# A change to a kernel

A Trainium2 kernel in raw Bass. Each change is traced through the code before it is run; then its result is given, and at the end why.

## The inputs

From the reference program:

~~~python
D_MODEL = 1024
BATCH = 1
SEQ = 512
DEPTH = 2
CHUNK = 64
N_META = 16
Q_BLOCK = 128
EPS = 1e-5
N_A_LAYERS = DEPTH // 2
N_B_LAYERS = DEPTH - N_A_LAYERS
DIFF_HEAD_DIM = 64
DIFF_HEADS = D_MODEL // (2 * DIFF_HEAD_DIM)
DIFF_V_DIM = 2 * DIFF_HEAD_DIM
ROPE_THETA = 500000.0
ROT_DIM = DIFF_HEAD_DIM // 4
MLA_HEADS = D_MODEL // 64
MLA_NOPE = 64
MLA_ROPE = 32
MLA_V = 64
Q_LORA = 3 * D_MODEL // 8
KV_LORA = D_MODEL // 4
MLA_ROPE_THETA = 10000.0
D_FF = 128 * ((8 * D_MODEL // 3 + 127) // 128)
CONV_W = 3
DEPTH_2 = 1
CONV_WIDTH = D_MODEL
CONV_K = 3
HEAD_DIM = 64
N_Q_HEADS = 8
N_KV_HEADS = 2
GQA_GROUP = N_Q_HEADS // N_KV_HEADS
WINDOW = 128
BLOCK = WINDOW
ROPE_THETA_2 = 10000.0
Q_WIDTH = N_Q_HEADS * HEAD_DIM
KV_WIDTH = N_KV_HEADS * HEAD_DIM
D_FF_2 = 2816
FFN_CONV_K = 3
IN_SIZES = (CONV_WIDTH, CONV_WIDTH, CONV_WIDTH, Q_WIDTH, KV_WIDTH, KV_WIDTH, D_MODEL, D_MODEL)
IN_WIDTH = sum(IN_SIZES)
IN_SPLITS = tuple(int(c) for c in np.cumsum(IN_SIZES)[:-1])
def setup_inputs(seed=0):
    out = dict(first_inputs(seed))
    for name, value in second_inputs(seed + 1).items():
        if name != "x":
            out[name + "_2"] = value
    return out
def setup_inputs(seed=0):
    import zlib
    import numpy as np
    out = dict(_drawn_inputs(seed))
    spreads = {}
    factors = {'kv_norm': 8.0,
     'kv_a_norm': 8.0,
     'b_attn_norm': 8.0,
     'b_q_a_norm': 8.0,
     'ffn_conv_b': 7.058,
     'norm_mix_w_2': 2.924,
     'b_attn_out_2': 44.136,
     'sinks_2': 43.346,
     'norm_ffn_w_2': 13.546,
     'ffn_conv_b_2': 18.775,
     'norm_final_w_2': 8.3,
     'b_in_2': 3.637}
    for name, (base, spread) in spreads.items():
        noise = np.random.default_rng([zlib.crc32(name.encode()), seed]).standard_normal(out[name].shape)
        drawn = base * np.exp(spread * noise) if base else spread * noise
        out[name] = __import__('jax').numpy.asarray(drawn.astype(out[name].dtype))
    for name, factor in factors.items():
        out[name] = (out[name] * factor).astype(out[name].dtype)
    return out
~~~

## The kernel

This version passes the check below. Parts that the changes do not touch are left out, as marked.

~~~python
from collections import namedtuple
from contextlib import ExitStack
import numpy as np
import concourse.bass as bass
from concourse import mybir
F32 = mybir.dt.float32
F32R = mybir.dt.float32r
I32 = mybir.dt.int32
ALU = mybir.AluOpType
ACT = mybir.ActivationFunctionType
AX = mybir.AxisListType
P = 128
# ... lines 13 to 29 left out
HB = 8
HW = HB * P
# ... lines 32 to 37 left out
J_WO = J_A + 4 * HEADS_A
J_F0 = J_WO + KD
FFN_HALVES = sum(2 * g + KD for g in GROUPS)
J_DD = J_F0 + FFN_HALVES
J_B = J_DD + 6
J_P = J_B + KKV
J_BO = J_P + PAIRS
J_F1 = J_BO + KD
J_C = J_F1 + FFN_HALVES
J_CO = J_C + TILES_C
J_AO = J_CO + KD
J_MX = J_AO + KD // 2
J_F2 = J_MX + KD
HALVES = J_F2 + FFN_HALVES
TL_WO = 0
TL_F0 = TL_WO + KD
TL_DD = TL_F0 + FFN_HALVES
TL_BO = TL_DD + 6
TL_F1 = TL_BO + KD
TL_C = TL_F1 + FFN_HALVES
TL_CO = TL_C + TILES_C
TL_AO = TL_CO + KD
TL_MX = TL_AO + KD
TL_F2 = TL_MX + KD
PAR_SIZES = (("a_attn_norm", 8), ("ffn_norm0", 8), ("kv_norm", 8), ("b_attn_norm", 8), ("ffn_norm1", 8),
             ("final_norm", 8), ("norm_mix", 8), ("norm_ffn2", 8), ("final_norm2", 8), ("a_sub", 1),
             ("kv_a", KKV), ("q_a", KQ), ("conv0", 3 * FF), ("convb0", FF), ("conv1", 3 * FF), ("convb1", FF),
             ("conv2", 3 * FF), ("convb2", FF), ("conv_mix", 3 * KD), ("b_in", TILES_C), ("b_attn_out", 8),
             ("sinks", 8), ("lam", 4 * 64))
PAR, NPAR = {}, 0
for _name, _n in PAR_SIZES:
    PAR[_name] = NPAR
    NPAR += _n
N_A, N_SUB, N_F0, N_DD, N_KV, N_KQ, N_BO, N_FIN1, N_MIX, N_F2, N_FIN2 = 0, 1, 9, 10, 11, 12, 13, 14, 15, 16, 17
ACC = {N_F0: 1, N_DD: 10, N_KV: 19, N_KQ: 20, N_BO: 22, N_FIN1: 31, N_MIX: 40, N_F2: 49, N_FIN2: 58}
SQ = {N_A: 0, N_SUB: 8, N_F0: 16, N_DD: 24, N_KV: 32, N_KQ: 34, N_BO: 37, N_FIN1: 45, N_MIX: 53, N_F2: 61, N_FIN2: 69}
X_A, X_F0, X_KV, X_CKV, X_CQ, X_F1, X_C, X_AO, X_F2 = 0, 8, 16, 24, 26, 29, 37, 45, 49
G_WO, G_F0, G_DQ, G_BO, G_F1, G_CO, G_MX, G_F2 = 0, 8, 30, 38, 46, 68, 76, 84
Down = namedtuple("Down", "s j tl T g0")
FAST_LAYERS = (0, 2)
FAST_GROUPS = (0, 1)
FAST_PAIRS = KD // 2
def down_phases():
    found = {}
    for layer, (j, tl, T, g0) in enumerate(((J_F0, TL_F0, T1, G_F0), (J_F1, TL_F1, T2, G_F1), (J_F2, TL_F2, T2, G_F2))):
        for n, g in enumerate(GROUPS):
            j, tl = j + 2 * g, tl + 2 * g
            if layer in FAST_LAYERS and n in FAST_GROUPS:
                found[layer, n] = Down(len(found), j, tl, T, g0)
            j, tl, g0 = j + KD, tl + KD, g0 + g
    return found
# ... lines 89 to 97 stand in the diff
    return (j + 2 * len([d for d in DOWNS.values() if d.j < j])) % 4
def chunk_slot(d, p, c):
    return (2 * ring(d.j) + 7 * p + c) % 8
def after_down(j):
    return j - KD in [d.j for d in DOWNS.values()]
SWAP8 = [i + 8 if i < 8 else i - 8 if i < 16 else i for i in range(32)]
SWAP16 = [(i + 16) % 32 for i in range(32)]
TWO_PI_A = 6.28125
TWO_PI_B = 0.0019350051879882812
TWO_PI_C = float(2 * np.pi - TWO_PI_A - TWO_PI_B)
ROUND = 12582912.0
def rotary_tables():
    pos = np.arange(T1, dtype=np.float32)
    tabs = np.zeros((4, P, T1), np.float32)
    tabs[0] = 1.0
    inv = (1.0 / (np.float32(500000.0) ** (np.arange(8, dtype=np.float32) / 8))).astype(np.float32)
    for block in (0, 64):
        for i in range(8):
            ang = pos * inv[i]
            for row, sign in ((block + i, -1.0), (block + 8 + i, 1.0)):
                tabs[0, row], tabs[1, row] = np.cos(ang), sign * np.sin(ang)
    inv = (1.0 / (np.float32(10000.0) ** (np.arange(16, dtype=np.float32) / 16))).astype(np.float32)
    for i in range(16):
        ang = pos * inv[i]
        for block in range(0, P, ROPE):
            for row, sign in ((block + i, -1.0), (block + 16 + i, 1.0)):
                tabs[2, row], tabs[3, row] = np.cos(ang), sign * np.sin(ang)
    tabs[0:2] *= np.float32(64.0 ** -0.25)
    tabs[2:4] *= np.float32(96.0 ** -0.25)
    return tabs
def shape_constants():
    c = np.zeros((P, 3 * P + 2), np.float32)
    c[:, 0:P] = np.eye(P)
    q, k = np.arange(P)[:, None], np.arange(P)[None, :]
    c[:, P:2 * P] = np.where(k > q, 0.0, NEG)
    c[:, 2 * P:3 * P] = np.where(k <= q, 0.0, NEG)
    inv = (np.float32(10000.0) ** (-np.arange(0, 64, 2, dtype=np.float32) / 64)).astype(np.float32)
    for p in range(P):
        n = p % 64
        c[p, 3 * P] = inv[16 * (n // 32) + n % 16]
        c[p, 3 * P + 1] = -1.0 if n % 32 < 16 else 1.0
    return c
UNIT_COLS = (528, 400, 272, 144, 128)
HEAD_KEYS = 512 - UNIT_COLS[1]
PIECES = [("k", 0), ("r", 0), ("q", 0), ("q", 1), ("k", 1)]
for _h in range(1, HEADS_B - 3):
    if _h % 2:
        PIECES += [("q", (_h + 3) // 2)]
        if _h % 4 == 1 and _h < HEADS_B - 4:
            PIECES += [("r", (_h + 3) // 4)]
    else:
# ... lines 149 to 160 left out
def wait(eng, semaphore, value):
    if not isinstance(value, int) or value > 0:
        eng.wait_ge(semaphore, value)
def program(nc, x_t, stream, params, positions, out):
    tabs_dram = nc.inline_tensor(rotary_tables(), "rotary_tables").ap()
    consts_dram = nc.inline_tensor(shape_constants(), "shape_constants").ap()
    with ExitStack() as ctx:
# ... lines 168 to 171 left out
        w_raw = sb("w_raw", [P, 4, HW])
        w_hi = sb("w_hi", [P, 4, HW], F32R)
        w_lo = sb("w_lo", [P, 4, HW], F32R)
# ... lines 175 to 185 left out
        r = sb("r", [P, T1])
        sq = sb("sq", [P, 2, T1])
        SCRATCH = 15680
        scratch = sb("scratch", [P, SCRATCH])
        scratch_at = nc.sbuf_base - 4 * SCRATCH
        ident = cst[:, 0:P]
        at = [0]
        def carve(n):
            at[0] += n
            assert at[0] <= SCRATCH
            return scratch[:, at[0] - n:at[0]]
        k_buf = carve(2 * T1).rearrange("p (a t) -> p a t", a=2)
        q_buf = carve(2 * T1).rearrange("p (a t) -> p a t", a=2)
        vt_buf = carve(T1)
        v_tok = carve(2 * 512).rearrange("p (a n) -> p a n", a=2)
        v_meta = carve(2 * P).rearrange("p (a n) -> p a n", a=2)
        o_buf = carve(KD * T1).rearrange("p (k t) -> p k t", k=KD)
        prob = carve(4 * T1).rearrange("p (a m t) -> p a m t", a=2, m=2)
        pt = carve(2 * 512).rearrange("p (a n) -> p a n", a=2)
        pt_meta = carve(2 * P).rearrange("p (a n) -> p a n", a=2)
        cos_r = carve(T1)
        sin_r = carve(T1)
        cos_t = carve(T1)
        sin_t = carve(T1)
        swapped = carve(T1)
        at_tables_end = at[0]
        at[0] = 0
        k_b = carve(4 * T1).rearrange("p (a t) -> p a t", a=4)
        q_b = carve(4 * T1).rearrange("p (a t) -> p a t", a=4)
        v_rest = carve(3 * D).rearrange("p (b n) -> p b n", b=3)
        v_meta_b = carve(D)
        o_b = carve(2 * T1).rearrange("p (a t) -> p a t", a=2)
        at_latent = at[0]
        pt_four, pt_mid, pt_rest = carve(640), carve(512), carve(768)
        pt_b = [pt_four, pt_mid, pt_rest[:, 0:384], pt_rest[:, 512:768], pt_rest[:, 384:512]]
        rot_b = carve(T1)
        at[0] = at_latent
        latent = carve(5 * T1).rearrange("p (k t) -> p k t", k=5)
        at[0] = at_tables_end
        prob_b = [carve(P)]
        at_prob = at[0]
        prob_b = [carve(n) for n in UNIT_COLS[:4]] + prob_b
        at[0] = at_prob
        r_lat = carve(T1)
        w_krope = swapped[:, 0:KD * ROPE].rearrange("p (b n) -> p b n", b=KD)
        v_last = sq[:, :, :].rearrange("p a t -> p (a t)")[:, 0:D]
        def v_block(b):
            return v_rest[:, b, :] if b < 3 else v_last if b == 3 else v_meta_b
        at[0] = 0
        a_pad = carve(T1 + 2)
        conv = carve(T1)
# ... lines 237 to 243 stand in the diff
        form_at = scratch_at + 4 * at[0]
        carve(2 * 4 * 3 * (T1 // 2))
        form_hi, form_lo = [nc.alloc_sbuf_tensor_at(f"form_{part}", [P, 4, 3, T1 // 2], F32R,
                                                    offset=form_at + n * 4 * 12 * (T1 // 2))
                            for n, part in enumerate(("hi", "lo"))]
        w_flat = w_raw[:, :, :].rearrange("p a n -> p (a n)")
        chunks_hi = w_hi[:, :, :].rearrange("p a (b n) -> p (a b) n", b=2)
        chunks_lo = w_lo[:, :, :].rearrange("p a (b n) -> p (a b) n", b=2)
        at[0] = 0
        y_val = carve(2 * T2).rearrange("p (a t) -> p a t", a=2)
        cc_val = carve(T2)
        cx_val = carve(T2)
        cb_val = carve(T2)
        mix_pad = carve(T2 + 2)
        mix_conv = carve(T2)
        mix_val = carve(T2)
        merged = (mix_val, mix_conv)
        o2 = carve(4 * T2).rearrange("p (g t) -> p g t", g=4)
        at_gates = at[0]
        k2 = carve(2 * T2).rearrange("p (g t) -> p g t", g=2)
        q2 = carve(4 * T2).rearrange("p (g t) -> p g t", g=4)
        vt2 = carve(T2)
        v2 = carve(T2).rearrange("p (b n) -> p b n", b=4)
        prob2 = carve(4 * 256).rearrange("p (i k) -> p i k", i=4)
        pt2 = carve(2 * 512).rearrange("p (b n) -> p b n", b=2)
        cos2 = carve(T2)
        sin2 = carve(T2)
        swapped2 = carve(T2)
        at[0] = at_gates
        gates = carve(2 * KD * T2).rearrange("p (g t) -> p g t", g=2 * KD)
        ang = prob2[:, :, :].rearrange("p i k -> p (i k)")[:, 0:T2]
        turns = prob2[:, :, :].rearrange("p i k -> p (i k)")[:, T2:2 * T2]
        red = pt2[:, 0, :]
        pos_f = pt2[:, 1, :]
        pos_i = turns.bitcast(I32)
        neg_max_b = small[:, 80:90]
        sums_b = small[:, 90:100]
        recips_b = small[:, 100:110]
        neg_max = small[:, 0:8]
        sums = small[:, 8:16]
        recips = small[:, 16:24]
        neg_lam = small[:, 24:25]
        lam_dot = small[:, 26:28]
        lam_exp = small[:, 28:30]
        sub_gain = small[:, 32:33]
        eps = small[:, 33:34]
        gain_c = small[:, 72:80]
        max2 = small[:, 40:44]
        neg2 = small[:, 44:48]
        sink_arg = small[:, 48:52]
        sink_exp = small[:, 52:56]
# ... lines 295 to 302 left out
        ps = ctx.enter_context(nc.psum_tensor("ps", [P, 8, 512], F32))
# ... lines 304 to 410 left out
        sum_step = sem("sum_step")
        chunk_hi = sem("chunk_hi")
        chunk_lo = sem("chunk_lo")
        chunk_lo_dve = sem("chunk_lo_dve")
        chunk_used = sem("chunk_used")
# ... lines 416 to 448 left out
            return t, nq, (META + P * (t - 1) if t else 0)
        def s_base(idx, m):
            return (2 + 2 * m) * 512 + 512 - (0 if idx else CH)
        def prob_slot(turn, idx):
            return 2 * ((turn + idx) % 2)
        def prob_of(slot):
            return prob[:, slot // 2, slot % 2, :]
        def scores_b(idx):
            at_ = (3 * 512 - HEAD_KEYS, 2 * 512, 4 * 512, 4 * 512 + 272, 4 * 512 + 416)[idx]
            t, nq, _ = unit(idx)
            return flat[0:nq, at_:at_ + META + P * t]
        def transposed_b(idx):
            at_ = (5 * 512, 7 * 512, 5 * 512, 6 * 512, 5 * 512 + 384)[idx]
            return flat[:, at_:at_ + P * (5 - idx)]
        def output_b(h, idx):
            rows = slice(64 * (idx % 2), 64 * (idx % 2) + 64)
            nq = unit(idx)[1]
            bank = (3, 3, 2, 2, 2)[idx] if h + 1 < HEADS_B else (4, 4, 7, 7, 7)[idx]
            return ps[rows, bank, 0:P] if idx < 4 else ps[rows, bank, P:P + nq]
        def group_end(idx):
            return 2 if idx < 2 else 5
        def column_b(h, idx):
            return 5 * (h % 2) + idx
        def rows_b(h):
            return slice(64 * (h % 2), 64 * (h % 2) + 64)
        def rope_rows_b(h):
            return slice(0, ROPE) if h % 2 else slice(NOPE, QB)
        def piece_end(piece):
            if closes_half(piece):
                return half_done, J_P + half_of(piece) + 1
            n = PIECES.index(piece)
            return piece_done, len([p for p in PIECES[:n + 1] if not closes_half(p)])
        def pieces_until(kind, n):
            return PIECES.index((kind, n)) + 1
        def used_at(d, p, c):
            if c == C_A22:
                return half_done, d.j + 2 * p + 2
            return chunk_used, 24 * d.s + CHUNK_ORDER.index((p, c)) + 1
        def free_at(d, n):
            return used_at(d, *divmod(n - 8, 7)) if n >= 8 else (half_done, d.j - 3 + n // 2)
        def hi_at(d, p, c):
            return (hi_ready, d.j + 2 * p + 2) if c == C_A22 else (chunk_hi, 24 * d.s + 6 * p + c + 1)
        def lo_at(d, p, c):
            if c == C_A22:
                return lo_ready, d.j + 2 * p + 2
            if c in (C_S1, C_S2):
                return chunk_lo_dve, 8 * d.s + 2 * p + c
            return chunk_lo, 16 * d.s + 4 * p + {C_A11: 1, C_A12: 2, C_S3: 3, C_S4: 4}[c]
        def raw_loaded_at(j):
            return raw_loaded[j % 4], 16 * (j // 4 + 1)
        def raw_chunk(d, p, n):
# ... lines 500 to 505 stand in the diff
        def kept(d, p, n):
            H = d.T // 2
            return sq[:, p % 2, n * H:(n + 1) * H]
        SPLITS = {N_F0: 0 + 1, N_BO: 0 + 2, N_F2: 0 + 3}
        block = ctx.enter_context(nc.Block())
        @block.sync
        def _(sp):
            def load_half(j, i=0):
                wait(sp, lo_ready, j - 3 + 4 * i)
                sp.dma_start(w_raw[:, j % 4, :], stream[j + 4 * i]).then_inc(raw_loaded[j % 4], 16)
            for j in range(4):
                sp.dma_start(h[:, 2 * j:2 * j + 2, :], x_t[:, 2 * j:2 * j + 2, :]).then_inc(x_loaded[j], 16)
                if j == 0:
                    load_half(0)
                if j == 2:
                    load_half(1)
            for j in range(2, 4):
                load_half(j)
            with sp.Fori(0, HALVES // 4 - 1) as i:
                for j in range(4, 8):
                    load_half(j, i)
            for j in range(HALVES // 4 * 4, HALVES):
                load_half(j)
            def store(m, n):
                sp.dma_start(out[:, m:m + 2, HALVES_OF_T[n]], h[:, m:m + 2, token_half(n)]).then_inc(stored, 16)
            sp.wait_ge(fin_ready, 2)
            store(2, 0)
            sp.wait_ge(fin_pool, 2)
            store(0, 0)
            sp.wait_ge(fin_ready, 4)
            store(4, 0)
            sp.wait_ge(fin_ready, 6)
            store(6, 0)
            sp.wait_ge(fin_ready, 8)
            store(2, 1)
            sp.wait_ge(fin_ready, 12)
            store(6, 1)
            sp.wait_ge(stored, 16 * KD)
        @block.gpsimd
        def _(pool):
            def lo_part(j, i=0, ordered=True):
                pool.wait_ge(hi_ready, j + 1 + 4 * i)
                if ordered:
                    wait(pool, half_done, j - 3 + 4 * i)
                for c in range(0, HW, HW // LO_CUTS):
                    cols = slice(c, c + HW // LO_CUTS)
                    last = nc.gpsimd.tensor_tensor(w_lo[:, ring(j), cols], w_raw[:, j % 4, cols],
                                                   w_hi[:, ring(j), cols].bitcast(F32), ALU.subtract)
                last.then_inc(lo_ready, 1)
            def lo_parts(j, end):
                with pool.Fori(0, (end - j) // 4) as i:
                    for m in range(4):
                        lo_part(j + m, i)
                for m in range(j + (end - j) // 4 * 4, end):
                    lo_part(m)
# ... lines 561 to 567 stand in the diff
                    last = nc.gpsimd.tensor_tensor(chunks_lo[:, slot, cols], src[:, cols],
                                                   chunks_hi[:, slot, cols].bitcast(F32), ALU.subtract)
                last.then_inc(*((lo_ready, 2) if c == C_A22 else (chunk_lo, 1)))
            def first_lo_part():
                for n in range(LO_CUTS):
                    if n == 0:
                        pool.wait_ge(first_hi_done, 1)
                    elif n == LO_CUTS // 2:
                        pool.wait_ge(hi_ready, 1)
                    cols = slice(n * (HW // LO_CUTS), (n + 1) * (HW // LO_CUTS))
                    nc.gpsimd.tensor_tensor(w_lo[:, 0, cols], w_raw[:, 0, cols], w_hi[:, 0, cols].bitcast(F32),
                                            ALU.subtract).then_inc(first_lo_done if n < LO_CUTS - 1 else lo_ready, 1)
            nc.gpsimd.memset(v_meta[:, :, :], 0.0)
            nc.gpsimd.memset(pt_meta[:, :, :], 0.0)
            nc.gpsimd.memset(prob[:, :, :, :], 0.0).then_inc(blocks_clear, 1)
            first_lo_part()
            for j in range(1, 4):
                lo_part(j)
            begun = 4
            for d in DOWNS.values():
                lo_parts(begun, d.j)
                for p in range(FAST_PAIRS):
                    for c in (C_A11, C_A12, C_S3, C_S4, C_A22):
                        lo_chunk(d, p, c)
                begun = d.j + KD + 4
                for j in range(d.j + KD, begun):
                    lo_part(j, 0, False)
            lo_parts(begun, HALVES)
            pool.wait_ge(gained, 2)
            for n in range(2):
                pool.wait_ge(r_copied, n + 1)
                for m in range(2):
                    hm = h[:, m, token_half(n)]
                    nc.gpsimd.tensor_tensor(hm, hm, acc[:, HALVES_OF_T[n]], ALU.mult).then_inc(fin_pool, 1)
        @block.tensor
        def _(pe):
            def passes(out_ap, j, b, xh, xl, k, cols, first, last):
                s, c = ring(j), slice(b * P, (b + 1) * P)
                nc.tensor.matmul(out_ap, w_hi[:, s, c], xh[:, k, cols], start=first, stop=False)
                nc.tensor.matmul(out_ap, w_hi[:, s, c], xl[:, k, cols], start=False, stop=False)
                return nc.tensor.matmul(out_ap, w_lo[:, s, c], xh[:, k, cols], start=False, stop=last)
            def tile(j, tl, blocks, xh, xl, T, ready, i=0, first=0):
                pe.wait_ge(lo_ready, j + 1 + 4 * i)
                wait(pe, tile_taken, tl - 1 - int(after_down(j)) + 4 * i)
                for bank, t0, n in chunks(T):
                    for b in range(blocks):
                        if ready and not bank:
                            pe.wait_ge(ready[0], ready[1] + b + 1)
                        last = passes(ps[:, 2 * (j % 2) + bank, 0:n], j, b, xh, xl, b,
                                      slice(first + t0, first + t0 + n), b == 0, b == blocks - 1)
                last.then_inc(half_done, 1)
# ... lines 619 to 661 left out
            def norm_sum(steps, T, src=acc, semaphore=acc_step, bank0=6, pieces=0):
                pe.wait_ge(semaphore, steps)
# ... lines 664 to 676 left out
            def form(d, c, q):
                H = d.T // 2
                if c in (C_S2, C_S3, C_A22):
                    n = (C_S2, C_S3, C_A22).index(c)
                    return form_hi[:, q, n, 0:H], form_lo[:, q, n, 0:H]
                k = 2 * q + (1 if c in (C_A12, C_S4) else 0)
                cols = slice(H, 2 * H) if c in (C_S1, C_S4) else slice(0, H)
                return g_hi[:, k, cols], g_lo[:, k, cols]
            def product(d, p, c, q0=0, q1=4):
                a, b, cc = pair_banks(p)
                bank = {C_A12: a, C_S1: b, C_S4: b}[c] if c in (C_A12, C_S1, C_S4) else cc
                if not q0:
# ... lines 689 to 691 left out
                    if c == C_S1:
                        pe.wait_ge(tile_taken, d.tl + (2 * p - 2 if p > 1 else p - 1))
                    if c == C_S2:
                        pe.wait_ge(u_copied, 8 * d.s + 2 * p + 1)
                    if c == C_S3:
                        pe.wait_ge(u_copied, 8 * d.s + 2 * p + 2)
                    if c == C_S4:
# ... lines 699 to 701 left out
                opens = c in (C_A11, C_S1, C_A12)
                out_ap, slot = ps[:, bank, 0:d.T // 2], chunk_slot(d, p, c)
                for q in range(q0, q1):
                    if p == 0:
                        if c in (C_S2, C_S3, C_A22):
                            pe.wait_ge(form_ready, 4 * d.s + q + 1)
                        else:
                            pe.wait_ge(g_ready, d.g0 + 2 * q + (2 if c in (C_A12, C_S4) else 1))
# ... lines 710 to 716 left out
            def down(d):
                product(d, 0, C_A11), product(d, 0, C_S1), product(d, 1, C_A11)
                product(d, 0, C_S2, 0, 3), product(d, 0, C_A12, 0, 3)
                product(d, 0, C_S2, 3), product(d, 0, C_A12, 3)
                product(d, 0, C_S3), product(d, 0, C_S4), product(d, 0, C_A22)
# ... lines 722 to 1139 left out
        def _(dve):
# ... lines 1141 to 1148 left out
            def split_sum(n, norm, T):
# ... lines 1150 to 1152 left out
                V.tensor_tensor(sum_lo[:, 0:T], acc[:, 0:T], sum_hi[:, 0:T].bitcast(F32),
                                ALU.subtract).then_inc(sum_parts, 1)
# ... lines 1155 to 1157 left out
            def operand(m, hm, g, x0, T, i=0):
                V.tensor_scalar(x_hi[:, m + 4 * i, 0:T], hm, g, None, ALU.mult).then_inc(xh_done, 1)
                dve.wait_ge(xh_done, x0 + m + 1 + 4 * i)
                V.scalar_tensor_tensor(x_lo[:, m + 4 * i, 0:T], hm, g, x_hi[:, m + 4 * i, 0:T].bitcast(F32),
                                       ALU.mult, ALU.subtract).then_inc(x_ready, 1)
            def parts(src, hi, lo, done, count, ready):
                V.tensor_copy(hi, src).then_inc(done, 1)
                dve.wait_ge(done, count + 1)
                V.tensor_tensor(lo, src, hi.bitcast(F32), ALU.subtract).then_inc(ready, 1)
# ... lines 1167 to 1171 left out
                    last_residual2(j)
                    return
                with dve.Fori(0, KD // 4) as i:
                    for m in range(4):
                        dve.wait_ge(half_done, j + m + 1 + 4 * i)
                        hm = cut(h[:, m + 4 * i, tok(T)], T)
                        V.tensor_tensor(hm, result(j + m, T), hm, ALU.add).then_inc(tile_taken, 1)
                        if norm is not None:
                            dve.wait_ge(tile_taken, tl + m + 1 + 4 * i)
                            if gain:
                                scaled_operand(m, gain, x0, T, i)
                            square_sum(m, norm, Tn, i)
                if norm in SPLITS:
                    split_sum(SPLITS[norm], norm, Tn)
            def last_residual2(j):
                steps, squares = ACC[N_FIN2], SQ[N_FIN2]
                def part_square_sum(m, n):
                    cols = HALVES_OF_T[n]
                    dve.wait_ge(sq_ready, squares + m + 1 + WHOLE * n)
                    dve.wait_ge(acc_step, steps + m + 1 + 3 * n)
                    V.tensor_tensor(acc[:, cols], acc[:, cols], sq[:, m % 2, cols], ALU.add).then_inc(acc_step, 1)
                def take_part(m, n):
                    dve.wait_ge(part_done, m - WHOLE + 1 + WHOLE * n)
                    hm = h[:, m, token_half(n)]
                    V.tensor_tensor(hm, part_result(m, n), hm, ALU.add).then_inc(part_taken, 1)
                def scale_part(m, n):
                    dve.wait_ge(r_ready, N_FIN2 + 1 + n)
                    hm = h[:, m, token_half(n)]
                    V.scalar_tensor_tensor(hm, hm, pcol("final_norm2", m), last_root(n), ALU.mult,
                                           ALU.mult).then_inc(fin_ready, 1)
                for m in range(WHOLE):
                    dve.wait_ge(half_done, j + m + 1)
                    V.tensor_tensor(h[:, m, META:T1], result(j + m, T2), h[:, m, META:T1], ALU.add).then_inc(tile_taken, 1)
                    square_sum(m, N_FIN2, T2)
                for m in range(WHOLE, KD):
                    take_part(m, 0)
                    if m < KD - 1:
                        part_square_sum(m, 0)
                take_part(WHOLE, 1)
                part_square_sum(WHOLE, 1)
                for m in range(WHOLE + 1, KD):
                    scale_part(2 * (m - WHOLE), 0)
                    take_part(m, 1)
                    if m < KD - 1:
                        part_square_sum(m, 1)
                        scale_part(2 * (m - WHOLE) + 1, 0)
                scale_part(KD - 1, 0)
                for m in range(2, KD):
                    scale_part(m, 1)
            def weight_sums(d, p):
                j, b = d.j + 2 * p, p % 2
# ... lines 1223 to 1237 stand in the diff
                V.tensor_tensor(chunks_lo[:, slot, :], chunk_source(d, p, c), chunks_hi[:, slot, :].bitcast(F32),
                                ALU.subtract).then_inc(chunk_lo_dve, 1)
            def products_taken(d, p):
                H, steps = d.T // 2, 16 * d.s + 4 * p
                a, b, cc = pair_banks(p)
                upper, lower = h[:, 2 * p, tok(d.T)], h[:, 2 * p + 1, T1 - d.T:T1 - H]
                last = h[:, 2 * p + 1, T1 - H:T1]
                if 0 < p < FAST_PAIRS - 1:
                    weight_sums(d, p + 1)
                dve.wait_ge(*used_at(d, p, C_S1))
                V.tensor_tensor(last, ps[:, b, 0:H], last, ALU.add).then_inc(post_step, 1)
                if p + 1 < FAST_PAIRS:
                    sum_low(d, p + 1, C_S1), sum_low(d, p + 1, C_S2)
                dve.wait_ge(u_copied, 8 * d.s + 2 * p + 2)
                V.tensor_tensor(upper, upper, sq[:, p % 2, 0:2 * H], ALU.add).then_inc(post_step, 1)
                dve.wait_ge(*used_at(d, p, C_S3))
                dve.wait_ge(post_step, steps + 1)
                V.tensor_tensor(last, ps[:, cc, 0:H], last, ALU.add).then_inc(post_step, 1)
                dve.wait_ge(*used_at(d, p, C_S4))
                dve.wait_ge(post_step, steps + 2)
                upper = upper.rearrange("p (c n) -> p c n", c=2)
                V.tensor_tensor(upper, ps[:, a:a + 2, 0:H], upper, ALU.add).then_inc(post_step, 1)
                dve.wait_ge(*used_at(d, p, C_A22))
                V.tensor_tensor(lower, ps[:, cc, 0:H], lower, ALU.add).then_inc(tile_taken, 2)
            def even_forms(d, jj, f0):
                H, q = d.T // 2, jj // 2
                e = hid_even[:, 0:3 * H].rearrange("p (n t) -> p n t", n=3)
                V.tensor_tensor(e[:, 1, :], e[:, 2, :], e[:, 0, :], ALU.subtract).then_inc(form_step, 1)
                dve.wait_ge(form_step, 12 * d.s + 3 * q + 1)
                parts(hid_even[:, 0:2 * H], g_hi[:, jj, 0:2 * H], g_lo[:, jj, 0:2 * H], gh_done, f0, g_ready)
            def odd_forms(d, jj, f0):
                H, q = d.T // 2, jj // 2
                e, x = [buf[:, 0:3 * H].rearrange("p (n t) -> p n t", n=3) for buf in (hid_even, forms)]
                o = hid[:, 0:2 * H]
                steps = 12 * d.s + 3 * q
                V.tensor_tensor(x[:, 0:2, :], o[:, H:2 * H].unsqueeze(1).to_broadcast([P, 2, H]), e[:, 1:3, :],
                                ALU.add).then_inc(form_step, 1)
                dve.wait_ge(form_step, steps + 2)
                V.tensor_tensor(x[:, 2, :], o[:, 0:H], x[:, 0, :], ALU.subtract).then_inc(form_step, 1)
                dve.wait_ge(form_step, steps + 3)
                parts(x, form_hi[:, q, :, 0:H], form_lo[:, q, :, 0:H], form_hi_done, 4 * d.s + q, form_ready)
                parts(o, g_hi[:, jj, 0:2 * H], g_lo[:, jj, 0:2 * H], gh_done, f0, g_ready)
            def ffn_pair(j, tl, jj, f, layer, g0, T, Tn, i=0, d=None, between=None):
                pair, c0 = FF * layer + f, T - Tn
                def tap(k):
                    o = PAR[f"conv{layer}"] + FF * k + f
                    return par[:, o:o + 1] if isinstance(i, int) else par[:, bass.ds(o + 2 * i, 1)]
                dve.wait_ge(half_done, j + 1 + 4 * i)
                V.tensor_tensor(cut(a_pad[:, 2:2 + T], T), result(j, T), cut(r[:, 0:T], T),
                                ALU.mult).then_inc(tile_taken, 1)
                dve.wait_ge(conv_start, pair + 1 + 2 * i)
# ... lines 1289 to 1316 left out
            def last_residual1(j, tl, T):
                steps, squares = ACC[N_FIN1], SQ[N_FIN1]
                clear_acc(N_FIN1)
                V.memset(acc2, 0.0).then_inc(acc_step, 1)
                def square_sums(m):
                    for n, (total, part) in enumerate(((acc[:, 0:T2], sq[:, m % 2, 0:T2]), (acc2, sq2[:, m % 2, :]))):
                        dve.wait_ge(sq_ready, squares + 2 * m + n + 1)
                        dve.wait_ge(acc_step, steps + 2 + 2 * m + n)
                        V.tensor_tensor(total, total, part, ALU.add).then_inc(acc_step, 1)
                for m in range(KD):
# ... lines 1327 to 1332 left out
                    V.scalar_tensor_tensor(x_lo[:, m, 0:T2], h[:, m, META:T1], gain_c[:, m:m + 1],
                                           x_hi[:, m, 0:T2].bitcast(F32), ALU.mult, ALU.subtract).then_inc(x_ready, 1)
                square_sums(KD - 1)
            def angle_steps():
                def turn_rest(src, dst, quarter):
                    return [
                        lambda: V.tensor_scalar(turns, src, 1.0 / (2 * np.pi), quarter / 4.0, ALU.mult, ALU.add),
                        lambda: V.tensor_scalar(turns, turns, ROUND, None, ALU.add),
                        lambda: V.tensor_scalar(turns, turns, ROUND, None, ALU.subtract),
# ... lines 1342 to 1349 left out
            def first_residual1(j, tl, T):
                steps = angle_steps()
                dve.wait_ge(pos_loaded, 16)
                for m in range(KD):
# ... lines 1354 to 1356 left out
                    for n in range(3 * m, min(3 * m + 3, len(steps))):
                        wait(dve, ang_step, n)
                        steps[n]().then_inc(ang_step, 1)
            def ffn(j, tl, layer, g0, T, norm, norm_next, gain=None, x0=0, Tn=None):
# ... lines 1361 to 1363 left out
                for n, g in enumerate(GROUPS):
                    d = DOWNS[layer, n] if (layer, n) in DOWNS else None
                    if d:
                        def before_last(m):
                            if m == g - 2:
                                return lambda: sum_low(d, 0, C_S1)
                            if m == g - 1:
                                return lambda: (sum_low(d, 0, C_S2), weight_sums(d, 1))
# ... lines 1372 to 1396 left out
            def rotate(rows, cols, dst, steps):
                V.tensor_tensor(swapped[rows, cols], swapped[rows, cols], sin_r[rows, cols], ALU.mult).then_inc(rot_step, 1)
                dve.wait_ge(rot_step, steps + 1)
# ... lines 1400 to 1512 left out
            def sub_lo(n):
                dve.wait_ge(gh_done, G_WO + n + 1)
                V.tensor_tensor(g_lo[:, n, :], o_buf[:, n, :], g_hi[:, n, :].bitcast(F32),
                                ALU.subtract).then_inc(g_ready, 1)
# ... lines 1517 to 1560 left out
            for m in range(4, KD):
                dve.wait_ge(xh_done, X_A + m + 1)
                V.scalar_tensor_tensor(x_lo[:, m, :], h[:, m, :], pcol("a_attn_norm", m), x_hi[:, m, :].bitcast(F32),
                                       ALU.mult, ALU.subtract).then_inc(x_ready, 1)
# ... lines 1565 to 1579 left out
            V.scalar_tensor_tensor(neg_lam, lam_exp[:, 1:2], -LAM_INIT, lam_exp[:, 0:1], ALU.add,
                                   ALU.subtract).then_inc(lam_step, 1)
# ... lines 1582 to 1594 left out
            def query_low(m):
                g = pcol("b_attn_norm", m)
                dve.wait_ge(gh_done, G_DQ + m + 1)
                V.scalar_tensor_tensor(g_lo[:, m, :], h[:, m, :], g, g_hi[:, m, :].bitcast(F32), ALU.mult,
                                       ALU.subtract).then_inc(g_ready, 1)
# ... lines 1600 to 1620 left out
            V.tensor_tensor(w_krope, w_krope, par[:, PAR["kv_norm"]:PAR["kv_norm"] + KD].unsqueeze(2).to_broadcast(
# ... lines 1622 to 1720 left out
            def window_scores(u):
# ... lines 1722 to 1726 left out
                mask = cst[:, P + k0:3 * P].unsqueeze(1).to_broadcast([P, 4, 2 * P - k0])
# ... lines 1728 to 1737 left out
            def window_probs(u):
# ... lines 1739 to 1746 left out
                V.tensor_tensor(prob2[:, :, k0:], prob2[:, :, k0:],
                                rec2.unsqueeze(2).to_broadcast([P, 4, 2 * P - k0]), ALU.mult).then_inc(p2_ready, 1)
# ... lines 1749 to 1771 left out
                    rotate2(m - 1)
                jj, part = divmod(m - 1 - 6, 3)
                if 0 <= jj < KD and part:
                    mix(jj, part == 1)
            dve.wait_ge(half_done, J_CO)
            dve.wait_ge(o2_taken, 8)
            for g in range(4):
                parts(o2[:, g, :], x_hi[:, g, 0:T2], x_lo[:, g, 0:T2], xh_done, X_AO + g, x_ready)
            dve.wait_ge(y_ready, TILES_C)
            with dve.Fori(0, KD // 4) as i:
                for m in range(4):
                    dve.wait_ge(half_done, J_CO + m + 1 + 4 * i)
                    V.tensor_tensor(gates[:, m + 4 * i, :], result(J_CO + m, T2), gates[:, m + 4 * i, :],
                                    ALU.mult).then_inc(tile_taken, 1)
            dve.wait_ge(tile_taken, TL_AO)
            def merged_low(m):
                dve.wait_ge(gh_done, G_MX + m + 1)
                V.tensor_tensor(g_lo[:, m, 0:T2], merged[m % 2], g_hi[:, m, 0:T2].bitcast(F32),
                                ALU.subtract).then_inc(g_ready, 1)
            for m in range(KD):
                if m % 2:
                    dve.wait_ge(half_done, J_AO + m // 2 + 1)
                else:
                    dve.wait_ge(first_of_two_done, m // 2 + 1)
                V.scalar_tensor_tensor(y_val[:, m % 2, :], result(J_AO + m, T2), pcol("b_attn_out", m),
                                       gates[:, KD + m, :], ALU.add, ALU.mult).then_inc(tile_taken, 1)
                if m:
                    merged_low(m - 1)
                dve.wait_ge(tile_taken, TL_AO + m + 1)
                wait(dve, g_ready, G_MX + m - 1)
                V.tensor_tensor(merged[m % 2], y_val[:, m % 2, :], gates[:, m, :], ALU.add).then_inc(merge_step, 1)
            merged_low(KD - 1)
            dve.wait_ge(h2_ready, KD)
            residual(J_MX, TL_MX, T2, N_F2, "norm_ffn2", X_F2)
            ffn(J_F2, TL_F2, 2, G_F2, T2, N_F2, N_FIN2)
        @block.scalar
        def _(act):
            A = nc.scalar
            act.dma_start(par[:, :], params).then_inc(par_loaded, 16)
            def log_exp_tables():
                A.preload_act_table_set("natural_log_exp_and_others")
            def hi_part(j, i=0, stride=4):
                if isinstance(j, int) and j >= HALVES:
                    return
                act.wait_ge(raw_loaded[j % 4], 16 * (j // 4 + 1) + 4 * stride * i)
                wait(act, half_done, j - 3 + stride * i)
                A.activation(w_hi[:, ring(j), :], w_raw[:, j % 4, :], ACT.Copy).then_inc(hi_ready, 1)
            def hi_after(d, m):
                j = d.j + KD + m
                act.wait_ge(*raw_loaded_at(j))
                act.wait_ge(*free_at(d, 7 * FAST_PAIRS + 2 * m))
# ... lines 1823 to 1830 stand in the diff
                A.activation(chunks_hi[:, chunk_slot(d, p, c), :], chunk_source(d, p, c), ACT.Copy
                             ).then_inc(*((hi_ready, 2) if c == C_A22 else (chunk_hi, 1)))
            def keep(d, p, n):
                act.wait_ge(*used_at(d, p, (C_A11, C_S2)[n]))
                wait(act, post_step, 16 * d.s + 4 * (p - 2) + 2)
                A.activation(kept(d, p, n), ps[:, pair_banks(p)[2], 0:d.T // 2], ACT.Copy).then_inc(u_copied, 1)
            def down(d):
                hi_chunk(d, 0, C_A22), hi_chunk(d, 1, C_A11)
                keep(d, 0, 0), keep(d, 0, 1)
                for c in range(1, 7):
                    hi_chunk(d, 1, c)
                for p in range(1, FAST_PAIRS - 1):
                    hi_chunk(d, p + 1, 0)
                    keep(d, p, 0)
                    hi_chunk(d, p + 1, 1), hi_chunk(d, p + 1, 2)
                    keep(d, p, 1)
                    for c in range(3, 7):
                        hi_chunk(d, p + 1, c)
                keep(d, FAST_PAIRS - 1, 0)
                hi_after(d, 0)
                keep(d, FAST_PAIRS - 1, 1)
                hi_after(d, 1), hi_after(d, 2)
            def square(src, k, sq0, taken, steps, T, i=0):
                act.wait_ge(*taken)
                wait(act, *steps)
                A.activation(sq[:, k % 2, 0:T], src, ACT.Square).then_inc(sq_ready, 1)
            def inverse_rms(norm, features, T, dst, bank0=6, mean=None):
                if mean is None:
                    act.wait_ge(ss_ready, norm + 1)
                    src = ps[:, bank0, 0:T2] if T == T2 else ps[:, bank0:bank0 + 2, 0:T // 2]
                else:
                    act.wait_ge(factor_step, 2)
                    src = mean
                A.activation(cut(dst[:, 0:T], T), src, ACT.Ln, bias=eps, scale=1.0 / features).then_inc(ln_done, 1)
                act.wait_ge(ln_done, norm + 1)
                A.activation(dst[:, 0:T], dst[:, 0:T], ACT.Exp, scale=-0.5).then_inc(r_ready, 1)
            def residual(j, tl, T, norm=None):
                if j + KD + 3 <= HALVES:
                    with act.Fori(0, KD // 4) as i:
                        for m in range(4):
                            hi_part(j + m + 3, i)
                            if norm is not None:
                                square(h[:, m + 4 * i, tok(T)], m, SQ[norm], (tile_taken, tl + m + 1 + 4 * i),
                                       (acc_step, ACC[norm] + m + 4 * i), T)
                else:
                    for m in range(WHOLE):
                        hi_part(j + m + 3)
                        square(h[:, m, tok(T)], m, SQ[norm], (tile_taken, tl + m + 1), (acc_step, ACC[norm] + m), T)
                        if m < 2:
                            A.activation(h[:, m, META:T1], h[:, m, META:T1], ACT.Copy,
                                         scale=pcol("final_norm2", m)).then_inc(gained, 1)
# ... lines 1882 to 1910 left out
            def ffn(j, tl, layer, T, norm, norm_next, Tn=None):
                f, pair0, Tn = 0, FF * layer, Tn or T
                for n, g in enumerate(GROUPS):
# ... lines 1914 to 1932 left out
                    if d:
                        hi_part(d.j - 1)
                        convolved(g - 2)
                        hi_chunk(d, 0, C_A11), hi_chunk(d, 0, C_S1)
                        hi_chunk(d, 0, C_S2), hi_chunk(d, 0, C_A12)
                        convolved(g - 1)
                        hi_chunk(d, 0, C_S3), hi_chunk(d, 0, C_S4)
# ... lines 1940 to 2088 left out
            A.activation(w_hi[:, 0, 0:HW // 2], w_raw[:, 0, 0:HW // 2], ACT.Copy).then_inc(first_hi_done, 1)
            A.activation(w_hi[:, 0, HW // 2:], w_raw[:, 0, HW // 2:], ACT.Copy).then_inc(hi_ready, 1)
# ... lines 2091 to 2222 left out
def pack_half(*blocks):
    out = np.zeros((P, HW), np.float32)
# ... lines 2225 to 2326 left out
~~~

## The check

Each version is built for the chip and then run in the instruction-level simulator with its race detector on. The run must end, and the outputs must be finite and agree with the reference within bounds. A version can fail by a data race, a semaphore race, a deadlock, NaN or inf, wrong values, a read of memory that it has not written, or a refusal by the build. The simulator fills memory that was never written with NaN and refuses most reads of bytes that still belong to an earlier tile.

## Change 1, to the kernel above

~~~diff
--- before.py
+++ after.py
@@ -89,9 +89,10 @@
 DOWNS = down_phases()
 C_A11, C_S1, C_S2, C_A12, C_S3, C_S4, C_A22 = range(7)
 CHUNK = HW // 2
-SUM_AT = {C_S3: 0, C_S1: 1, C_S2: 2, C_S4: 3}
+SUM_AT = {C_S3: 0, C_S4: 1}
+SUM_BANK = {C_S1: 6, C_S2: 7}
 RAW_AT = {C_A12: 0, C_A11: 1, C_A22: 2}
-SUM_STEP = {C_S3: 1, C_S1: 1, C_S2: 2, C_S4: 3}
+SUM_STEP = {C_S1: 1, C_S2: 2, C_S3: 3, C_S4: 4}
 CHUNK_ORDER = [(0, C_A11), (0, C_S1), (1, C_A11), (0, C_S2), (0, C_A12), (0, C_S3), (0, C_S4)]
 CHUNK_ORDER += [(p, c) for p in range(1, FAST_PAIRS) for c in range(C_A22) if (p, c) not in CHUNK_ORDER]
 def ring(j):
@@ -237,7 +238,7 @@
         silu = carve(T1)
         b_val = carve(T1)
         hid = carve(T1)
-        sums_w = carve(2 * 4 * CHUNK).rearrange("p (b c n) -> p b c n", b=2, c=4)
+        sums_w = carve(2 * 2 * CHUNK).rearrange("p (b c n) -> p b c n", b=2, c=2)
         hid_even = carve(3 * (T1 // 2))
         forms = carve(3 * (T1 // 2))
         carve(-(scratch_at // 4 + at[0]) % 8)
@@ -500,6 +501,8 @@
             at_ = HW * ((d.j + 2 * p) % 4) + CHUNK * n
             return w_flat[:, at_:at_ + CHUNK]
         def chunk_source(d, p, c):
+            if c in SUM_BANK:
+                return ps[:, SUM_BANK[c], 0:CHUNK]
             return sums_w[:, p % 2, SUM_AT[c], :] if c in SUM_AT else raw_chunk(d, p, RAW_AT[c])
         def pair_banks(p):
             return 2 * (p % 2), 2 * (p % 2) + 1, 4 + p % 2
@@ -561,7 +564,7 @@
             def lo_chunk(d, p, c):
                 pool.wait_ge(*hi_at(d, p, c))
                 if c == C_A22:
-                    pool.wait_ge(sum_step, 12 * d.s + 3 * p + 3)
+                    pool.wait_ge(sum_step, 16 * d.s + 4 * p + 4)
                 src, slot = chunk_source(d, p, c), chunk_slot(d, p, c)
                 for n in range(0, CHUNK, CHUNK // 2):
                     cols = slice(n, n + CHUNK // 2)
@@ -1223,15 +1226,17 @@
                 dve.wait_ge(*raw_loaded_at(j))
                 dve.wait_ge(*raw_loaded_at(j + 1))
                 wait(dve, chunk_lo, 16 * d.s + 4 * (p - 1))
-                a11, a12, a21 = raw_chunk(d, p, 1), raw_chunk(d, p, 0), raw_chunk(d, p, 3)
-                at_ = HW * (j % 4) + CHUNK
-                a11_a22 = w_flat[:, at_:at_ + 2 * CHUNK].rearrange("p (a n) -> p a n", a=2)
-                V.tensor_tensor(sums_w[:, b, 0:2, :], a21.unsqueeze(1).to_broadcast([P, 2, CHUNK]), a11_a22,
-                                ALU.subtract).then_inc(sum_step, 1)
-                dve.wait_ge(sum_step, 12 * d.s + 3 * p + 1)
-                V.tensor_tensor(sums_w[:, b, 2, :], a11, sums_w[:, b, 1, :], ALU.subtract).then_inc(sum_step, 1)
-                dve.wait_ge(sum_step, 12 * d.s + 3 * p + 2)
-                V.tensor_tensor(sums_w[:, b, 3, :], a12, sums_w[:, b, 2, :], ALU.subtract).then_inc(sum_step, 1)
+                wait(dve, chunk_lo_dve, 8 * d.s + 2 * p)
+                a11, a12, a21, a22 = [raw_chunk(d, p, n) for n in (1, 0, 3, 2)]
+                s1, s2 = [ps[:, SUM_BANK[c], 0:CHUNK] for c in (C_S1, C_S2)]
+                s3, s4 = sums_w[:, b, 0, :], sums_w[:, b, 1, :]
+                steps = 16 * d.s + 4 * p
+                V.tensor_tensor(s1, a21, a22, ALU.subtract).then_inc(sum_step, 1)
+                dve.wait_ge(sum_step, steps + 1)
+                V.tensor_tensor(s2, a11, s1, ALU.subtract).then_inc(sum_step, 1)
+                V.tensor_tensor(s3, a21, a11, ALU.subtract).then_inc(sum_step, 1)
+                dve.wait_ge(sum_step, steps + 2)
+                V.tensor_tensor(s4, a12, s2, ALU.subtract).then_inc(sum_step, 1)
             def sum_low(d, p, c):
                 slot = chunk_slot(d, p, c)
                 dve.wait_ge(*hi_at(d, p, c))
@@ -1823,8 +1828,8 @@
                 act.wait_ge(*free_at(d, 7 * FAST_PAIRS + 2 * m + 1))
                 A.activation(w_hi[:, ring(j), :], w_raw[:, j % 4, :], ACT.Copy).then_inc(hi_ready, 1)
             def hi_chunk(d, p, c):
-                if c in SUM_AT:
-                    act.wait_ge(sum_step, 12 * d.s + 3 * p + SUM_STEP[c])
+                if c in SUM_STEP:
+                    act.wait_ge(sum_step, 16 * d.s + 4 * p + SUM_STEP[c])
                 else:
                     act.wait_ge(*raw_loaded_at(d.j + 2 * p + (1 if c == C_A22 else 0)))
                 act.wait_ge(*free_at(d, 7 * p + c))
~~~

### Trace

1. Hunks in order.
   - Constants: `SUM_AT` keeps S3 and S4 (columns 0, 1), `SUM_BANK = {C_S1: 6, C_S2: 7}` is new, and `SUM_STEP` becomes S1..S4 = 1..4.
   - `sums_w` shrinks from 2x4 to 2x2 chunks, so `hid_even`, `forms` and `form_hi`/`form_lo` move down in `scratch`.
   - `chunk_source` returns PSUM bank 6 or 7 for S1/S2.
   - The Pool's `lo_chunk` for A22 waits `sum_step` at `16 * d.s + 4 * p + 4`.
   - `weight_sums` gains a wait on `chunk_lo_dve` and issues four subtractions, s1 and s2 into PSUM, s3 and s4 into SBUF.
   - `hi_chunk` on the Scalar engine waits `16 * d.s + 4 * p + SUM_STEP[c]`.

2. Arithmetic. The old broadcast gave a21 - a11 in column 0 (S3) and a21 - a22 in column 1 (S1), then S2 = a11 - S1 and S4 = a12 - S2. The list `(1, 0, 3, 2)` names a11, a12, a21, a22, agreeing with `RAW_AT` (A12: 0, A11: 1, A22: 2). The new s1..s4 hold the same four values.

3. Operand rules. `CHUNK` = 1024 / 2 = 512 fp32, exactly one 2 KiB bank. The Trainium skill's PSUM page allows VectorE 4-byte writes there and at most one PSUM tensor input. s2 takes a11 from SBUF and s1 from PSUM; s4 takes a12 and s2; `sum_low` takes one PSUM source and `chunks_hi` from SBUF. GpSimd must not touch PSUM: its loop is `(C_A11, C_A12, C_S3, C_S4, C_A22)`, none of them in `SUM_BANK`. All legal.

4. Counts. Four increments per p and `FAST_PAIRS` = 4 give 16 per down phase. For s=0: p=0 yields 1..4, p=1 5..8, p=3 13..16; s=1 starts at 16. The A22 wait at +4 falls after every raw read of that pair, so `lo_ready += 2`, which permits `load_half` to refill, still comes after all the sums. The chain s1 -> s2 waits +1, and s2 -> s4 waits +2. s3 needs no earlier sum.

5. Is the single S1/S2 copy overwritten early? `weight_sums(d, p)` waits `chunk_lo_dve` at `8 * d.s + 2 * p`. By `lo_at`, the S2 low part of p-1 brings it to 8s + 2(p-1) + 2 = 8s + 2p. That `sum_low` waits `hi_at`, so the Scalar engine's read has ended as well. For p=1 in s=0 the value is 2, for p=3 it is 6, and for s=1, p=0 it is 8, the last value of s=0. The overwrite is ordered.

6. Can that wait hang the Vector queue? `before_last` issues `sum_low(d, 0, C_S2)` ahead of `weight_sums(d, 1)`. `products_taken(d, 0)` issues the p=1 lows, and `products_taken(d, 1)` then starts with `weight_sums(d, 2)`. Each awaited increment stands earlier in the same queue, so no new cycle forms. S3's later step belongs to the same function call, which finishes without help from S3's consumer.

7. `sums_w` slots: s3 and s4 for p reuse those of p-2. The kept wait `chunk_lo` at 16s + 4(p-1) covers the four Pool parts of p-2 that `chunk_lo` counts, S3 and S4 among them, each made after its hi part. Closed. The shrink is 2048 floats; the moved form buffers stay inside `scratch` and inside the bytes the old layout used. Which older buffers are still live there depends in part on omitted lines.

8. Who else uses banks 6 and 7? `norm_sum` has `bank0=6` and `inverse_rms` reads it. The ffn pairs multiply by `r`, the product of that read, before the down phase, and the next norm sum follows later Vector additions. `tile` uses banks 0 to 3, and `pair_banks` gives 0..3 and 4, 5. The placement of `weight_sums(d, 0)` is left out.

9. Two engines in bank 6 at once? After s1 completes, `sum_step` = steps + 1. Two waits are met by that single value. On the Vector engine, `dve.wait_ge(sum_step, steps + 1)` releases `V.tensor_tensor(s2, a11, s1, ...)`, which reads all 512 columns of bank 6. On the Scalar engine, `act.wait_ge(sum_step, 16 * d.s + 4 * p + SUM_STEP[c])` with `SUM_STEP[C_S1]` = 1 releases an activation reading bank 6. These two waits do not order the pair. The old code had the same simultaneous read, but in SBUF, where the Scalar and Vector engines share no port.

10. Does another wait separate them? Take s=0, p=2. The Scalar queue runs `hi_chunk(d, 2, 0)`, `keep(d, 1, 0)`, `hi_chunk(d, 2, 1)`. The first waits `free_at(d, 14)` = `used_at(d, 0, C_A22)`; S1's slot wait is `free_at(d, 15)` = `used_at(d, 1, C_A11)`, and the PE issues that product early. The Vector queue ends `products_taken(d, 0)` on the same A22 event, adds `lower`, then runs s1 and s2. The Scalar side has one 512-column copy and one 264-column copy before it needs S1; the Vector side has one 264-column add and s1. They arrive close together, and no wait names s2's completion on the Scalar side.

11. The same holds in bank 7: s4 reads s2 once `sum_step` is steps + 2, and `hi_chunk` for S2 is released at the same +2. s3 only delays s4; it does not order the reads.

12. Does a read beside a read matter? The PSUM page states that a ScalarE read with a VectorE read in one bank and quadrant raises `PSUM_COLLISION`, and that colliding readers mostly get wrong data. All 128 partitions are touched by both. The kernel elsewhere shows care: `group_end` returns 2 for idx < 2 and 5 otherwise, matching how `scores_b` packs units into shared banks. Here no such ordering is present.

13. Weighing. Values, counts, slot reuse and engine rules hold. The fault met is an unordered pair of reads by two engines in bank 6, first possible at the first `weight_sums` whose S1 the Scalar engine is ready for, and again in bank 7. What remains open is whether the detector counts two reads as a bank conflict. The forecast is a PSUM bank conflict between the Scalar copy of S1 and the Vector subtraction forming S2.

Verdict before the run: it fails with a data race (chance of passing: 30 in 100).

### Result

The version failed with a data race.

~~~text
PsumBankConflict: PSUM bank conflict (core 0): Activation READ(ps) and the earlier DVE READ(ps) both use PSUM bank 6, partitions 0-31, and nothing orders them: the earlier instruction is DVE instruction #561 and engine Activation is only synchronized with DVE instructions through #560.
Prior Instruction I-14934 : DVE TensorTensor wait:S[sum_step]>=9 out=[dt.float32@ps_set+3584:[[4096, 128], [1, 512]]] in=[dt.float32@w_raw_set+512:[[4096, 128], [1, 512]], dt.float32@ps_set+3072:[[4096, 128], [1, 512]]] op=AluOpType.subtract  update:S[sum_step]++1
Current Instruction I-19361 : ACT Activation wait:S[chunk_used]>=3 out=[dt.float32r@w_hi_set+3584:[[4096, 128], [1, 512]]] in=[dt.float32@ps_set+3072:[[4096, 128], [1, 512]], 0, 1, 0] func=ActivationFunctionType.Copy  update:S[chunk_hi]++1
~~~

## Trying a fix

Step 9 found this fault, and step 11 its twin in bank 7. The DVE line's `sum_step` >= 9 is s2 at s=0, p=2. The Activation's `chunk_used` >= 3 is the slot wait of S1. Instruction #560 is s1. Each copy must await its bank's last subtraction.

~~~diff
--- before.py
+++ after.py
@@ -93,5 +93,5 @@
 SUM_BANK = {C_S1: 6, C_S2: 7}
 RAW_AT = {C_A12: 0, C_A11: 1, C_A22: 2}
-SUM_STEP = {C_S1: 1, C_S2: 2, C_S3: 3, C_S4: 4}
+SUM_STEP = {C_S1: 2, C_S2: 4, C_S3: 3, C_S4: 4}
 CHUNK_ORDER = [(0, C_A11), (0, C_S1), (1, C_A11), (0, C_S2), (0, C_A12), (0, C_S3), (0, C_S4)]
 CHUNK_ORDER += [(p, c) for p in range(1, FAST_PAIRS) for c in range(C_A22) if (p, c) not in CHUNK_ORDER]
~~~

S1's copy now follows s2, and S2's copy follows s4; `sum_low` already waits for each copy, so the two engines alternate in both banks. Totals and space are unchanged. No cycle is added, since `weight_sums` needs nothing from the current pair's copies after s1. The risk is a hidden fault: left-out users of banks 6 and 7, or the moved form buffers. The printed waits make that fairly unlikely. Chance of passing: 82 in 100.

The patched version passed the check.

The pass confirms that both copies are ordered and that no hidden fault shows in the simulator; the patched version was not run on a chip. `C_S1: 2` and `C_S2: 4` cure the fault by a true order. "its bank's last subtraction" holds only inside `weight_sums`: `sum_low` subtracts from that bank after the copy. S2's copy now also waits for s3, which issuing s4 before s3, with counts to match, would avoid. No run tested bank 7 alone.

## Why change 1 failed

The rule comes from the message, and the PSUM page of the Trainium skill states it for reads against reads too: two engines may not be in one bank and quadrant unless something orders them. In the first kernel the same two reads fell in SBUF, where the Scalar and Vector engines share no port.

On a chip, overlapping reads raise `PSUM_COLLISION` and mostly return wrong data; whether they overlap in time is not run.

The trace in hindsight. Step 9 decided it, and step 10 worked the very trip that the message names. The result settles the doubt left in step 13: the detector does count two reads as a bank conflict. Step 11's second pair in bank 7 was not reported; it is a real fault of the failing version by the same rule, and the patched version does not have it, since S2's copy waits for the count that s4 raises. Steps 7 and 8 left the liveness of the moved buffers and the place of `weight_sums(d, 0)` to left-out lines; the patched version keeps both as they were and passed.

To carry over. When an operand moves from SBUF to PSUM, list every pair of accesses by two engines, reads and writes alike, that share a bank and a quadrant, and check that something orders them, since two reads that were harmless in SBUF conflict in one bank and quadrant.
